# A change to a kernel

A Trainium2 kernel in raw Bass. Each change is traced through the code before it is run; then its result is given, and at the end why.

## The inputs

From the reference program:

~~~python
D_MODEL = 1024
BATCH = 1
SEQ = 512
DEPTH = 1
DEC_BATCH = 8
DEC_SEQ = 8
PAST_LEN = 4096
PAGE_SIZE = 128
N_HEADS = 8
HEAD_K = D_MODEL // N_HEADS
HEAD_V = D_MODEL // N_HEADS
QK_WIDTH = N_HEADS * HEAD_K
V_WIDTH = N_HEADS * HEAD_V
QKV_WIDTH = 2 * QK_WIDTH + V_WIDTH
SHORT_CONV = 4
CHUNK = 64
CONF_WIDTH = D_MODEL
CONF_KERNEL = 31
D_FF = 4 * D_MODEL
EPS = 1e-6
IN_WIDTH = QKV_WIDTH + 2 * N_HEADS + V_WIDTH + 2 * CONF_WIDTH + 2 * D_MODEL
kernel_name = 'hybrid_gdn_conformer_step'
_drawn_inputs = setup_inputs
def setup_inputs(seed: int = 0) -> dict:
    key = jax.random.key(seed)
    ks = jax.random.split(key, 24)
    nrm = jax.random.normal
    x_prompt = nrm(ks[0], (BATCH, SEQ, D_MODEL), jnp.float32)
    x_sample = nrm(ks[1], (DEC_BATCH, DEC_SEQ, D_MODEL), jnp.float32)
    state_delta = nrm(ks[2], (DEPTH, DEC_BATCH, N_HEADS, HEAD_K, HEAD_V), jnp.float32) * HEAD_K ** -0.5
    state_qkv_conv = nrm(ks[3], (DEPTH, DEC_BATCH, SHORT_CONV - 1, QKV_WIDTH), jnp.float32)
    state_conf_conv = nrm(ks[4], (DEPTH, DEC_BATCH, CONF_KERNEL - 1, CONF_WIDTH), jnp.float32)
    w_in = nrm(ks[5], (DEPTH, D_MODEL, IN_WIDTH), jnp.float32) * D_MODEL ** -0.5
    conv_qkv_w = nrm(ks[6], (DEPTH, SHORT_CONV, QKV_WIDTH), jnp.float32) * SHORT_CONV ** -0.5
    a_log = jnp.log(jax.random.uniform(ks[7], (DEPTH, N_HEADS), jnp.float32, 1.0, 16.0))
    dt = jnp.exp(jax.random.uniform(ks[8], (DEPTH, N_HEADS), jnp.float32, np.log(1e-3), np.log(1e-1)))
    dt_bias = dt + jnp.log(-jnp.expm1(-dt))
    delta_norm_g = 1.0 + 0.1 * nrm(ks[9], (DEPTH, HEAD_V), jnp.float32)
    conf_dw_w = nrm(ks[10], (DEPTH, CONF_KERNEL, CONF_WIDTH), jnp.float32) * CONF_KERNEL ** -0.5
    conf_dw_b = 0.02 * nrm(ks[11], (DEPTH, CONF_WIDTH), jnp.float32)
    conf_ln_g = 1.0 + 0.1 * nrm(ks[12], (DEPTH, CONF_WIDTH), jnp.float32)
    conf_ln_b = 0.02 * nrm(ks[13], (DEPTH, CONF_WIDTH), jnp.float32)
    w_out = nrm(ks[14], (DEPTH, D_MODEL, D_MODEL), jnp.float32) * D_MODEL ** -0.5
    g_pre_mix = 1.0 + 0.1 * nrm(ks[15], (DEPTH, D_MODEL), jnp.float32)
    g_post_mix = 1.0 + 0.1 * nrm(ks[16], (DEPTH, D_MODEL), jnp.float32)
    g_pre_ffn = 1.0 + 0.1 * nrm(ks[17], (DEPTH, D_MODEL), jnp.float32)
    g_post_ffn = 1.0 + 0.1 * nrm(ks[18], (DEPTH, D_MODEL), jnp.float32)
    w_up = nrm(ks[19], (DEPTH, D_MODEL, D_FF), jnp.float32) * D_MODEL ** -0.5
    w_down = nrm(ks[20], (DEPTH, D_FF, D_MODEL), jnp.float32) * D_FF ** -0.5
    return {'x_prompt': x_prompt, 'x_sample': x_sample,
            'state_delta': state_delta, 'state_qkv_conv': state_qkv_conv,
            'state_conf_conv': state_conf_conv,
            'w_in': w_in, 'conv_qkv_w': conv_qkv_w, 'a_log': a_log, 'dt_bias': dt_bias,
            'delta_norm_g': delta_norm_g, 'conf_dw_w': conf_dw_w, 'conf_dw_b': conf_dw_b,
            'conf_ln_g': conf_ln_g, 'conf_ln_b': conf_ln_b, 'w_out': w_out,
            'g_pre_mix': g_pre_mix, 'g_post_mix': g_post_mix, 'g_pre_ffn': g_pre_ffn,
            'g_post_ffn': g_post_ffn, 'w_up': w_up, 'w_down': w_down}
def setup_inputs(seed=0):
    import zlib
    import numpy as np
    out = dict(_drawn_inputs(seed))
    spreads = {}
    factors = {'conf_ln_b': 5.136}
    for name, (base, spread) in spreads.items():
        noise = np.random.default_rng([zlib.crc32(name.encode()), seed]).standard_normal(out[name].shape)
        drawn = base * np.exp(spread * noise) if base else spread * noise
        out[name] = jnp.asarray(drawn.astype(out[name].dtype))
    for name, factor in factors.items():
        out[name] = (out[name] * factor).astype(out[name].dtype)
    return out
~~~

## The kernel

This version passes the check below. Parts that the changes do not touch are left out, as marked.

~~~python
from contextlib import ExitStack
import numpy as np
import concourse.bass as bass
import concourse.mybir as mybir
F32 = mybir.dt.float32
F32R = mybir.dt.float32r
BF16 = mybir.dt.bfloat16
ACT = mybir.ActivationFunctionType
ALU = mybir.AluOpType
P = 128
D = 1024
H = 8
KB = D // P
SEQ = 512
NS, LS = 8, 8
SMP = NS * LS
TOK = SEQ + SMP
HALF = TOK // 2
# ... lines 19 to 26 left out
FFN_GROUPS = 4
# ... lines 28 to 30 left out
JOBS = FFN_JOB0 + FFN_GROUPS * 2 * H
RING = 4
LEVELS = 7
STEPS = LEVELS + 1
LEVELS_S = 3
STEPS_1 = 20
Z, GA, GB, CA, CB, Q, K, V = range(8)
# ... lines 38 to 43 stand in the diff
           ("lvl_s", LEVELS_S * SMP), ("strict", P), ("colm", NS * SMP), ("rowm", NS)]
OFF, _o = {}, 0
for _n, _w in _LAYOUT:
    OFF[_n] = (_o, _o + _w)
# ... lines 48 to 50 left out
PARAMS = ["pre_mix", "post_mix", "pre_ffn", "post_ffn", "ln_g", "ln_b", "delta_g"]
TAPW = 3 * QK_TAPS + CF_TAPS + 1
HALO = 3 * NS * (QK_TAPS - 1) + NS * (CF_TAPS - 1)
def build(nc, x_t, w_all, w_log, log_par, consts, params, taps, halos, s_in,
          y_out, s_prompt, s_sample, qkv_rows, conf_rows):
    with ExitStack() as ctx:
        def sb(name, width, dt=F32):
            return ctx.enter_context(nc.sbuf_tensor(name, [P, width], dt))
        def sem(name):
            return ctx.enter_context(nc.semaphore(name))
# ... lines 61 to 76 left out
        xt = nc.alloc_sbuf_tensor_at("xt", [P, KB, TOK], F32, offset=work_at)
# ... lines 78 to 80 left out
        def blocks(name, dt=F32):
            return ctx.enter_context(nc.sbuf_tensor(name, [P, KB, TOK], dt))
        in_hi, in_lo = blocks("in_hi", F32R), blocks("in_lo", F32R)
        o_a = blocks("o_a")
        gate = blocks("gate")
        conf = blocks("conf")
        raw = ctx.enter_context(nc.sbuf_tensor("raw", [P, RING, KB, P], F32))
        w_hi = ctx.enter_context(nc.sbuf_tensor("w_hi", [P, 2, KB, P], F32R))
        w_lo = ctx.enter_context(nc.sbuf_tensor("w_lo", [P, 2, KB, P], F32R))
# ... lines 90 to 99 left out
        csum = sb("csum", TOK)
        ps = ctx.enter_context(nc.psum_tensor("ps", [P, 8, 512], F32))
        mask_in = gate[:].rearrange("p k t -> p (k t)")[:, 0:CONSTS - WIDE]
        def con(nm, rows=P):
            a, b = OFF[nm]
            return cst[0:rows, a:b] if b <= WIDE else masks[0:rows, a - WIDE:b - WIDE]
# ... lines 106 to 111 left out
        def pcol(nm, k):
            a = PARAMS.index(nm) * KB + k
            return par[:, a:a + 1]
# ... lines 115 to 118 left out
        def g2(i):
            return ps[:, 4 + i:6 + i, 0:HALF]
        def two(ap):
            return ap.rearrange("p (a b) -> p a b", a=2)
# ... lines 123 to 136 left out
        def seqs(ap, first, width, start, n):
            return ap[:, first:first + NS * width].rearrange("p (s t) -> p s t", s=NS)[
                :, :, start:start + n]
        EXTS = (v["extq"], v["extk"], v["extv"])
        CONV = (v["qc"], v["kc"], v["vc"])
        G, GAM, EGAM, KOF, BETA = range(5)
# ... lines 143 to 149 stand in the diff
        y_stored = sem("y_stored")
        w_high, w_low, job_done = sem("w_high"), sem("w_low"), sem("job_done")
        act_read = sem("act_read")
        dve_read = sem("dve_read")
        in_ready = sem("in_ready")
        squares, sums, scale = sem("squares"), sem("sums"), sem("scale")
        x_scaled, high_ready = sem("x_scaled"), sem("high_ready")
# ... lines 157 to 180 left out
        ln_scale, ln_scaled, b_silu, b_gated = sem("ln_scale"), sem("ln_scaled"), sem("b_silu"), sem("b_gated")
        mixed = sem("mixed")
        y_sq, y_sum, ms_ps, ms_scale = sem("y_sq"), sem("y_sum"), sem("ms_ps"), sem("ms_scale")
        y_scaled, mid_ready = sem("y_scaled"), sem("mid_ready")
        mid_sq, ms2_ps, ms2_log = sem("mid_sq"), sem("ms2_ps"), sem("ms2_log")
        f_ready, f_high = sem("f_ready"), sem("f_high")
        out_sq, ms3_ps, var3, ms3_log = sem("out_sq"), sem("ms3_ps"), sem("var3"), sem("ms3_log")
        expo, out_scale, out_scaled, y_ready = sem("expo"), sem("out_scale"), sem("out_scaled"), sem("y_ready")
        def last(n):
            return isinstance(n, int) and n == H
        def first(n):
            return isinstance(n, int) and n == 0
        def jobs(n):
            return FIRST if first(n) else LAST if last(n) else MIDDLE
        def done_slot(n, j):
# ... lines 196 to 202 stand in the diff
            def weights(m, off, dst=None):
                j = 8 * m + off
                if not (isinstance(j, int) and j < RING):
                    sp.wait_ge(w_high, j - RING + 1)
                    sp.wait_ge(w_low, j - RING + 1)
# ... lines 208 to 223 stand in the diff
                    sp.dma_start(halo[:], halos[0]).then_inc(halo_landed, 16)
                for j in jobs(n):
                    weights(n, j + 2)
                if not last(n):
                    sp.wait_ge(halo_used, 4 * n + 4)
                    sp.dma_start(halo[:], halos[n + 1] if isinstance(n, int) else
                                 halos[bass.ds(n + 1, 1)].rearrange("a p c -> (a p) c")).then_inc(
                                     halo_landed, 16)
                    sp.wait_ge(crows_ready, n + 1)
                    sp.dma_start(conf_rows[n] if isinstance(n, int) else
                                 conf_rows[bass.ds(n, 1)].rearrange("a p c -> (a p) c"),
                                 c_rows[:]).then_inc(crows_stored, 16)
                if not first(n):
                    d = n - 1
                    sp.wait_ge(s_ready, TILES * n)
                    sp.dma_start(s_prompt[d] if isinstance(n, int) else
                                 s_prompt[bass.ds(d, 1)].rearrange("a p c -> (a p) c"),
                                 v["s"]).then_inc(states_stored, 16)
                    sp.wait_ge(ss_ready, n + 1)
                    sp.dma_start(s_sample[d] if isinstance(n, int) else
                                 s_sample[bass.ds(d, 1)].rearrange("a p c -> (a p) c"),
                                 v["ss"]).then_inc(states_stored, 16)
                if not last(n):
                    sp.wait_ge(qrows_ready, 3 * n + 3)
                    sp.dma_start(qkv_rows[n] if isinstance(n, int) else
                                 qkv_rows[bass.ds(n, 1)].rearrange("a p c -> (a p) c"),
                                 q_rows[:]).then_inc(qrows_stored, 16)
                    if not first(n):
                        sp.wait_ge(states_stored, 32 * n)
                    sp.dma_start(v["ss"], s_in[n] if isinstance(n, int) else
# ... lines 254 to 256 left out
            with sp.Fori(1, H) as n:
                phase(n)
            phase(H)
            sp.wait_ge(states_stored, 32 * H)
            for off in (5, 6, 7):
                weights(8, off)
            sp.wait_ge(head_out, H + 1)
            sp.dma_start(xt[:], x_t).then_inc(x_again, 16)
# ... lines 265 to 272 stand in the diff
            sp.wait_ge(qrows_stored, 16 * H)
        @block.tensor
        def _(pe):
            mm = nc.tensor.matmul
            def segment(m, off, i, hi, lo, waits=None, free=()):
                if i == 0:
                    pe.wait_ge(w_high, 8 * m + off + 1)
                    pe.wait_ge(w_low, 8 * m + off + 1)
                    for s_, n_ in free:
                        pe.wait_ge(s_, n_)
                w = off % 2
                for k in (2 * i, 2 * i + 1):
                    if waits:
                        pe.wait_ge(waits[0], waits[1] + k + 1)
                    for p3, (a, b) in enumerate(((w_hi, hi), (w_lo, hi), (w_hi, lo))):
                        for h in range(2):
                            r = mm(ps[:, 2 * w + h, 0:HALF], a[:, w, k],
                                   b[:, k, h * HALF:(h + 1) * HALF],
# ... lines 291 to 306 stand in the diff
                pe.wait_ge(log_zero, 1)
                for t in range(5):
                    n = P if t < TILES else SMP
                    for k in range(KB):
                        for part in (in_hi, in_lo):
                            r = mm(g(3)[0:n, 16 * t:16 * t + 16],
                                   part[:, k, P * t:P * t + n].bitcast(F32),
                                   wlog[:, 16 * k:16 * k + 16],
                                   start=k == 0 and part is in_hi, stop=k == KB - 1 and part is in_lo)
                r.then_inc(log_ps, 1)
                pe.wait_ge(log_dve, 4)
                for i, (a, b) in enumerate((("tri", "tri_s"), ("suf", "suf_s"))):
                    mm(g(2)[:, 64 * i:64 * i + 32], con(a), cols[:, 0:32], start=True, stop=True)
                    r = mm(g(2)[0:SMP, 64 * i + 32:64 * i + 40], con(b, SMP), cols[0:SMP, 32:40],
                           start=True, stop=True)
                r.then_inc(cum_ps, 1)
            def phase(n):
                gdn, proj = not first(n), not last(n)
                segs = 0
                for s in range(32):
                    if last(n):
                        if s in LAST_SEGS:
# ... lines 329 to 339 stand in the diff
                        continue
                    if s == 0:
                        pe.wait_ge(ss_ready, n)
                        pe.wait_ge(kq_sq, 2 * n - 1)
                        ones_sum(g2(0), v["gk"]).then_inc(kq_sums, 1)
                        pe.wait_ge(o_log, n)
                        pe.wait_ge(kq_sq, 2 * n)
                        ones_sum(g2(2), v["vt"]).then_inc(kq_sums, 1)
                    if s == 2:
                        pe.wait_ge(kq_scale, 4 * n)
                        pe.wait_ge(kq_ready, 2 * n - 1)
                        for c in range(TILES):
                            nc.tensor.transpose(tile(g(0), c), tile(v["kn"], c), con("ident"))
                        nc.tensor.transpose(g(2)[0:SMP, 0:P], sm(v["kn"], P), con("ident")).then_inc(k_tr, 1)
                        for c in range(TILES):
                            nc.tensor.transpose(tile(g(1), c), tile(v["vc"], c), con("ident"))
                        nc.tensor.transpose(g(3)[0:SMP, 0:P], sm(v["vc"], P), con("ident")).then_inc(v_tr, 1)
# ... lines 357 to 458 left out
                    if s == 30:
                        pe.wait_ge(um_ready, n)
                        pe.wait_ge(s_ready, TILES * n)
                        for q in range(2):
                            r = mm(g(q), smw(v["ko"]), v["um"][0:SMP, q * SEQ:(q + 1) * SEQ],
                                   start=True, stop=True)
                        r.then_inc(ss_ps, 1)
                    if s == 31:
                        pe.wait_ge(o_sq, n)
                        pe.wait_ge(o_read, 2 * n)
                        ones_sum(g2(2), v["gk"]).then_inc(o_sums, 1)
                    if last(n) and s == 18:
                        pe.wait_ge(csum_done, H + 1)
                        pe.wait_ge(act_read, 63)
                        ones_sum(job_ps(0), csum).then_inc(mu_ps, 1)
                    if last(n) and 21 <= s < 29:
                        k = s - 21
                        pe.wait_ge(xc_sq, k + 1)
                        ones_sum(job_ps(0), v[("c4", "extq")[k % 2]][:, 0:TOK], k == 0,
                                 k == KB - 1).then_inc(var_ps, 1)
            phase(0)
# ... lines 480 to 513 stand in the diff
            return (24 + d, 28 + d, 32) if first(n) else (4 + 3 * d // 2, 8 + 3 * d // 2, 12 + 3 * d // 2)
        def evac(n, s):
            for j, kind in jobs(n).items():
                if done_slot(n, j) + 1 == s:
# ... lines 518 to 520 left out
        def _(act):
            A = nc.scalar.activation
            def log_exp():
                act.preload_act_table_set("natural_log_exp_and_others")
            def split(m, off):
                act.wait_ge(raw_landed[off % RING], 32 * m + 16 * (off // RING) + 16)
                if not (isinstance(m, int) and 8 * m + off < 2):
# ... lines 528 to 545 stand in the diff
                lp = g(3)[:, 0:80].rearrange("p (t c) -> p t c", t=5)
                log_exp()
                act.wait_ge(log_landed, 32)
                A(sc[:, 160:168], lpar[:, H:2 * H], ACT.Exp)
# ... lines 550 to 554 left out
                A(sc[:, 80:120], sc[:, 40:80], ACT.Exp, scale=-1.0).then_inc(log_act, 1)
                act.wait_ge(log_act, 3)
                A(sc[:, 120:160], sc[:, 80:120], ACT.Ln, bias=1.0).then_inc(log_act, 1)
                act.wait_ge(log_dve, 5)
                A(cols[:, 80:120], g(2)[:, 0:40], ACT.Exp).then_inc(cols_ready, 1)
                A(cols[:, 120:160], g(2)[:, 64:104], ACT.Exp).then_inc(cols_ready, 1)
            def squares_kq(n):
                act.wait_ge(act_conv, 3 * n + 2)
                A(v["gk"][:, 0:TOK], v["kc"], ACT.Square).then_inc(kq_sq, 1)
                A(v["vt"][:, 0:TOK], v["qc"], ACT.Square).then_inc(kq_sq, 1)
            def phase(n):
                gdn = not first(n)
                if gdn:
                    log_exp()
                for s in range(33):
# ... lines 570 to 573 left out
                    if pos is not None:
                        act.wait_ge(job_done, 8 * n - 2 + pos)
                        src = job_ps((pos + 1) % 2)
                        if j == Z:
                            A(two(v["zs"]), src, ACT.Silu).then_inc(act_read, 1)
                        if j == GA:
                            act.wait_ge(gext_ready, n if last(n) else n + 1)
                            A(two(v["sig"]), src, ACT.Sigmoid).then_inc(act_read, 1)
# ... lines 582 to 651 left out
                    if s == 22:
                        act.wait_ge(kd_ps, n)
                        A(v["kn"][:, 0:SEQ], g(0), ACT.Copy, scale=-1.0).then_inc(kd_ready, 1)
                        A(sm(v["kn"], P), g(2)[:, 0:SMP], ACT.Copy, scale=-1.0).then_inc(kd_ready, 1)
                    if s in (22, 24, 26, 28):
                        c = (s - 22) // 2
                        act.wait_ge(u_ps, TILES * n - 3 + c)
                        A(tile(v["u"], c), g(1)[:, 0:P], ACT.Copy,
                          scale=hc[:, 5 * BETA + c:5 * BETA + c + 1]).then_inc(u_ready, 1)
                    if s == 25:
                        act.wait_ge(us_ps, n)
                        A(smw(v["u"]), g(2)[0:SMP, 0:P], ACT.Copy,
                          scale=hc[0:SMP, 5 * BETA + 4:5 * BETA + 5]).then_inc(us_ready, 1)
# ... lines 665 to 669 left out
                    if s == 29:
# ... lines 671 to 675 left out
                        src = o_a[:, n - 1] if isinstance(n, int) else \
                            o_a[:, bass.ds(n - 1, 1)].rearrange("p a b -> p (a b)")
                        act.nop(nofuse=True)
                        A(v["gk"][:, 0:TOK], src, ACT.Square).then_inc(o_sq, 1)
                    if s == 31:
                        log_exp()
                        act.wait_ge(o_sums, n)
                        A(two(v["at"]), g2(2), ACT.Ln, scale=1.0 / P, bias=con("eps")).then_inc(o_log, 1)
                        act.wait_ge(o_log, n + 1)
                        A(v["at"], v["at"], ACT.Exp, scale=-0.5).then_inc(o_scale, 1)
                        if not last(n):
                            squares_kq(n)
                    if last(n) and 20 <= s < 28:
# ... lines 689 to 691 left out
                            act.wait_ge(var_ps, k - 1)
                        A(v[("c4", "extq")[k % 2]][:, 0:TOK], conf[:, k], ACT.Square).then_inc(xc_sq, 1)
            phase(0)
# ... lines 695 to 700 stand in the diff
            act.wait_ge(ln_scale, 1)
            A(v["c31"], v["c31"], ACT.Exp, scale=-0.5).then_inc(ln_scale, 1)
            for k in range(KB):
                act.wait_ge(ln_scaled, k + 1)
                A(conf[:, k], conf[:, k], ACT.Silu, scale=pcol("ln_g", k),
                  bias=pcol("ln_b", k)).then_inc(b_silu, 1)
            for k in range(KB):
                act.wait_ge(mixed, k + 1)
                if k == 0:
# ... lines 710 to 716 stand in the diff
                if j >= 2:
                    act.wait_ge(y_sum, j - 1)
                A(v[("c4", "extq")[j % 2]][:, 0:TOK], gate[:, j], ACT.Square).then_inc(y_sq, 1)
            log_exp()
            act.wait_ge(ms_ps, 1)
            A(two(v["c31"]), g2(0), ACT.Ln, scale=1.0 / D, bias=con("eps")).then_inc(ms_scale, 1)
            act.wait_ge(ms_scale, 1)
            A(v["c31"], v["c31"], ACT.Exp, scale=-0.5).then_inc(ms_scale, 1)
# ... lines 725 to 758 stand in the diff
            A(gate[:, 3], gate[:, 3], ACT.Ln, scale=1.0 / D, bias=con("eps")).then_inc(ms3_log, 1)
            act.wait_ge(expo, 1)
            A(gate[:, 4], gate[:, 4], ACT.Exp, scale=-1.0).then_inc(out_scale, 1)
        @block.vector
        def _(dve):
            ve = nc.vector
            def tt(out, a, b, op):
                return ve.tensor_tensor(out, a, b, op)
            def stt(out, a, s_, b, op0, op1):
                return ve.scalar_tensor_tensor(out=out, in0=a, scalar=s_, in1=b, op0=op0, op1=op1)
# ... lines 769 to 773 left out
            ve.memset(csum[:], 0.0).then_inc(csum_done, 1)
            dve.sem_inc(ss_ready, 1)
            dve.sem_inc(head_out, 1)
# ... lines 777 to 789 stand in the diff
                sc = v["gk"]
                r3 = lambda ap: ap.rearrange("p (t h) -> p t h", t=5)
                dve.wait_ge(log_ps, 1)
                lp = g(3)[:, 0:80].rearrange("p (t c) -> p t c", t=5)
                tt(r3(sc[:, 0:40]), lp[:, :, H:2 * H], lpar[:, 0:H].unsqueeze(1).to_broadcast([P, 5, H]),
                   ALU.add).then_inc(log_dve, 1)
                dve.wait_ge(log_act, 4)
                dve.wait_ge(log_dve, 1)
                stt(sc[:, 200:240], sc[:, 0:40], 0.0, sc[:, 120:160], ALU.max, ALU.add).then_inc(log_dve, 1)
                dve.wait_ge(log_dve, 2)
                stt(r3(cols[:, 0:40]), r3(sc[:, 200:240]), -1.0,
# ... lines 801 to 807 left out
            def conf_taps(h, a, b):
                ge = v["gext"]
                out_s = v["c31"][:, SEQ:TOK].rearrange("p (s t) -> p s t", s=NS)
                for t in range(a, b):
                    w = ct[:, t:t + 1]
                    if t == 0:
                        ve.tensor_scalar(v["c31"][:, 0:SEQ], ge[:, 0:SEQ], w, None, ALU.mult).then_inc(conv31, 1)
# ... lines 815 to 817 left out
                    stt(v["c31"][:, 0:SEQ], ge[:, t:t + SEQ], w, v["c31"][:, 0:SEQ], ALU.mult,
                        ALU.add).then_inc(conv31, 1)
# ... lines 820 to 822 left out
            def qkv_conv(n, i, a, b):
                e, c4 = EXTS[i], v["c4"]
                out_s = c4[:, SEQ:TOK].rearrange("p (s t) -> p s t", s=NS)
                if a == 0:
                    dve.wait_ge(act_read, 8 * n + (3 if first(n) else -2) + i)
# ... lines 828 to 931 left out
            def convolutions(n, s):
                gdn, proj = not first(n), not last(n)
# ... lines 934 to 961 left out
            def phase(n):
                gdn = not first(n)
                if gdn:
                    if isinstance(n, int):
                        src = cols[:].rearrange("p (a h) -> p a h", h=H)[:, :, n - 1:n]
                    else:
                        src = cols[:].rearrange("p (a h) -> p a h", h=H)[:, :, bass.ds(n - 1, 1)]
                    dve.wait_ge(cols_ready, 2)
                    ve.tensor_copy(hc[:].unsqueeze(2), src).then_inc(hc_ready, 1)
                for s in range(32):
                    if not gdn or s < 1:
                        convolutions(n, s)
                    if first(n) and s == 20:
                        logits()
                    if last(n) and 20 <= s < 28:
# ... lines 977 to 979 left out
                        tt(conf[:, k], conf[:, k], csum[:], ALU.subtract).then_inc(xc_ready, 1)
                    if gdn:
# ... lines 982 to 984 left out
                if first(n):
                    qkv_conv(n, 2, 0, QK_TAPS)
            phase(0)
            with dve.Fori(1, H) as n:
                phase(n)
            phase(H)
            dve.wait_ge(ln_scale, 2)
# ... lines 992 to 998 stand in the diff
                    tt(in_lo[:, k - 1], conf[:, k - 1], in_hi[:, k - 1].bitcast(F32),
                       ALU.subtract).then_inc(in_ready, 1)
            dve.wait_ge(high_ready, 16)
            tt(in_lo[:, 7], conf[:, 7], in_hi[:, 7].bitcast(F32), ALU.subtract).then_inc(in_ready, 1)
            dve.wait_ge(mixed, 8)
            for k in range(KB):
                ve.memset(o_a[:, k], 0.0).then_inc(dve_read, 1)
            dve.wait_ge(ms_scale, 2)
            dve.wait_ge(x_again, 16)
# ... lines 1008 to 1015 stand in the diff
                    dve.wait_ge(high_ready, 16 + k)
                    stt(in_lo[:, k - 1], conf[:, k - 1], pcol("pre_ffn", k - 1),
                        in_hi[:, k - 1].bitcast(F32), ALU.mult, ALU.subtract).then_inc(in_ready, 1)
            dve.wait_ge(high_ready, 24)
            stt(in_lo[:, 7], conf[:, 7], pcol("pre_ffn", 7), in_hi[:, 7].bitcast(F32),
                ALU.mult, ALU.subtract).then_inc(in_ready, 1)
            def group(gr):
                for j in range(8):
                    dve.wait_ge(act_read, 8 * gr + 73 + j)
                    tt(f_tmp[:, 2 + j % 2], f_tmp[:, j % 2], f_tmp[:, j % 2], ALU.mult).then_inc(f_square, 1)
                    dve.wait_ge(f_square, 8 * gr + 3 + j)
                    dve.wait_ge(f_high, 8 * gr + 1 + j)
                    tt(f_lo[:, j], f_tmp[:, 2 + j % 2], f_hi[:, j].bitcast(F32),
                       ALU.subtract).then_inc(f_ready, 1)
                for j in range(8):
                    dve.wait_ge(job_done, 16 * gr + 81 + j)
                    tt(two(o_a[:, j]), two(o_a[:, j]), job_ps(j % 2), ALU.add).then_inc(dve_read, 1)
            with dve.Fori(0, FFN_GROUPS) as gr:
                group(gr)
            dve.wait_ge(ms2_log, 2)
            dve.wait_ge(ms3_ps, 1)
            tt(two(gate[:, 3]), g2(2), two(gate[:, 2]), ALU.mult).then_inc(var3, 1)
# ... lines 1038 to 1044 stand in the diff
                    ALU.add).then_inc(y_ready, 1)
        @block.gpsimd
        def _(pool):
            gp = nc.gpsimd
            def tt(out, a, b, op):
                return gp.tensor_tensor(out, a, b, op)
            def split(m, off):
                pool.wait_ge(w_high, 8 * m + off + 1)
# ... lines 1053 to 1059 stand in the diff
                cr = c_r[(l - 1) % 2]
                if l == 3:
                    pool.wait_ge(c_tr, n)
                if l > 3:
                    pool.wait_ge(x_ps, LEVELS * n - 10 + l)
                if l == STEPS:
                    r = tt(pr(v["db"]), pr(v["at"]), bc(con("strict")), ALU.mult)
# ... lines 1067 to 1071 left out
            def phase(n):
                gdn, proj = not first(n), not last(n)
                if gdn:
                    pool.wait_ge(hc_ready, n)
                    tt(pr(v["dm"]), bc(con("tri")), hcol(G), ALU.mult)
                    tt(sm(v["dm"]), con("tri_s", SMP), hcol_s(G, SMP), ALU.mult).then_inc(gtri_ready, 1)
                    tt(pr(v["qk"]), bc(con("big")), hcol(GAM), ALU.add)
                    tt(sm(v["qk"]), con("big_s", SMP), hcol_s(GAM, SMP), ALU.add).then_inc(gm_ready, 1)
                for s in range(33):
# ... lines 1081 to 1084 left out
                    if j == GA:
                        pool.wait_ge(act_read, 8 * n - 2 + pos)
                        tt(v["zs"], v["zs"], v["sig"], ALU.mult).then_inc(zs_ready, 1)
# ... lines 1088 to 1126 left out
                    if gdn and s == 13:
                        pool.wait_ge(conf_ready, n)
                        if isinstance(n, int):
                            src = conf[:, n - 1]
                        else:
                            src = conf[:, bass.ds(n - 1, 1)].rearrange("p a b -> p (a b)")
                        pool.wait_ge(csum_done, n)
                        tt(csum[:], csum[:], src, ALU.add).then_inc(csum_done, 1)
# ... lines 1135 to 1140 left out
                    if s == 6:
                        pool.wait_ge(c_ready, STEPS * n - 7)
                        tt(pr(u_r), bc(con("ident")), pr(c_r[0].bitcast(F32)), ALU.subtract)
                        tt(v["us"][0:SMP], con("ident", SMP)[:, 0:SMP], c_s[0][0:SMP], ALU.subtract).then_inc(u0_ready, 1)
# ... lines 1145 to 1151 left out
                    if s == 19:
                        pool.wait_ge(t_ready, LEVELS * n)
                        tt(pr(v["um"]), pr(t_r.bitcast(F32)), bc(con("ident")), ALU.subtract).then_inc(tmi_ready, 1)
                    if s == 22:
                        pool.wait_ge(kd_ready, 2 * n)
                        tt(v["um"][:, 0:NS * SMP].rearrange("p (q t) -> p q t", q=NS),
                           sm(v["kn"], P).unsqueeze(1).to_broadcast([P, NS, SMP]),
                           con("colm").rearrange("p (q t) -> p q t", q=NS), ALU.mult).then_inc(kdm_ready, 1)
                    if s == 26:
                        pool.wait_ge(us_ready, n)
                        tt(v["um"][0:SMP, :].rearrange("p (q c) -> p q c", q=NS),
                           smw(v["u"]).unsqueeze(1).to_broadcast([SMP, NS, P]),
                           con("rowm", SMP).unsqueeze(2).to_broadcast([SMP, NS, P]),
# ... lines 1165 to 1168 left out
                           v["ss"].rearrange("p (q c) -> p q c", q=NS),
                           v["eg"][:, SEQ + LS - 1:TOK:LS].unsqueeze(2).to_broadcast([P, NS, P]),
                           ALU.mult).then_inc(ss_decayed, 1)
            phase(0)
# ... lines 1173 to 1183 stand in the diff
                    pool.wait_ge(y_sum, j)
# ... lines 1185 to 1206 stand in the diff
                        if j:
                            pool.wait_ge(out_sum, j)
                            tt(gate[:, 5], gate[:, 5], src, ALU.add).then_inc(out_sum, 1)
                        else:
                            gp.tensor_copy(gate[:, 5], src).then_inc(out_sum, 1)
# ... lines 1212 to 1217 stand in the diff
    same = a // LS == b // LS
    out = np.zeros((P, CONSTS), np.float32)
    def put(nm, value, at=0):
# ... lines 1221 to 1248 left out
_OUTS = [("y", (P, KB, TOK)), ("s_prompt", (H, P, P)), ("s_sample", (H, P, NS * P)),
         ("qkv_rows", (H, P, 81)), ("conf_rows", (H, P, 9 * (CF_TAPS - 1)))]
def kernel(x_prompt, x_sample, state_delta, state_qkv_conv, state_conf_conv, w_in, conv_qkv_w,
# ... lines 1252 to 1271 left out
    for gr in range(FFN_GROUPS):
# ... lines 1273 to 1303 left out
    y, sp, ss, qr, cr = (np.asarray(res[k + "_out"]) for k, _ in _OUTS)
# ... lines 1305 to 1311 left out
~~~

## The check

Each version is built for the chip and then run in the instruction-level simulator with its race detector on. The run must end, and the outputs must be finite and agree with the reference within bounds. A version can fail by a data race, a semaphore race, a deadlock, NaN or inf, wrong values, a read of memory that it has not written, or a refusal by the build. The simulator fills memory that was never written with NaN and refuses most reads of bytes that still belong to an earlier tile.

## Change 1, to the kernel above

~~~diff
--- before.py
+++ after.py
@@ -38,6 +38,8 @@
 FIRST = {3: CA, 4: CB, 5: Q, 6: K, 7: V}
 MIDDLE = {0: Q, 1: K, 2: V, 3: CA, 4: CB, 5: Z, 6: GA, 7: GB}
 LAST = {0: Z, 1: GA, 2: GB}
+POOL_BLOCKS = (5, 6, 7)
+STORE_ORDER = (0, 1, 5, 2, 3, 6, 4, 7)
 LAST_SEGS = (0, 3, 6, 8, 10, 12, 14, 16, 18, 21, 24, 27)
 _LAYOUT = [("ident", P), ("ones", P), ("tri", P), ("suf", P), ("tri_s", SMP), ("suf_s", SMP),
            ("eps", 1), ("eps128", 1), ("big", P), ("big_s", SMP), ("lvl", LEVELS * P),
@@ -143,7 +145,7 @@
         c_s = (v["cs0"], v["cs1"])
         u_all = v["dm"]
         raw_landed = [sem(f"raw_landed{r}") for r in range(RING)]
-        consts_landed, x_landed, taps_landed = sem("consts_landed"), sem("x_landed"), sem("taps_landed")
+        consts_landed, x_landed, taps_landed = sem("consts_landed"), [sem(f"x_landed{i}") for i in range(KB // 2)], sem("taps_landed")
         log_landed, halo_landed, ss_landed = sem("log_landed"), sem("halo_landed"), sem("ss_landed")
         x_again = sem("x_again")
         states_stored, crows_stored, qrows_stored = sem("states_stored"), sem("crows_stored"), sem("qrows_stored")
@@ -196,7 +198,9 @@
             return (8, 16, 27)[j] if last(n) else 4 * j + 3
         mid_sum, out_sum = sem("mid_sum"), sem("out_sum")
         o_log, f_square, tmi_ready = sem("o_log"), sem("f_square"), sem("tmi_ready")
-        masks_landed = sem("masks_landed")
+        masks_landed, x_scaled_p, pair_sums = sem("masks_landed"), sem("x_scaled_p"), sem("pair_sums")
+        y_scaled_p, y_ready_p, out_scaled_p = sem("y_scaled_p"), sem("y_ready_p"), sem("out_scaled_p")
+        b_gated_d, out_gained_p = sem("b_gated_d"), sem("out_gained_p")
         block = ctx.enter_context(nc.Block())
         @block.sync
         def _(sp):
@@ -208,16 +212,17 @@
                 sp.dma_start(raw[:, off % RING], w_all[j] if isinstance(j, int) else
                              w_all[bass.ds(j, 1)].rearrange("a p k c -> p (a k) c")).then_inc(
                                  raw_landed[off % RING], 16)
-            sp.dma_start(xt[:, 0:4], x_t[:, 0:4]).then_inc(x_landed, 16)
-            sp.dma_start(xt[:, 4:8], x_t[:, 4:8]).then_inc(x_landed, 16)
+            for k in range(0, KB, 2):
+                sp.dma_start(xt[:, k:k + 2], x_t[:, k:k + 2]).then_inc(x_landed[k // 2], 16)
             sp.dma_start(cst[:], consts[:, 0:WIDE]).then_inc(consts_landed, 16)
             sp.dma_start(par[:], params).then_inc(consts_landed, 16)
-            weights(0, 0)
+            for j in range(2):
+                weights(0, j)
             sp.dma_start(tap[:], taps).then_inc(taps_landed, 16)
             sp.dma_start(mask_in, consts[:, WIDE:CONSTS]).then_inc(masks_landed, 16)
             sp.dma_start(lpar[:], log_par).then_inc(log_landed, 16)
             sp.dma_start(wlog[:], w_log).then_inc(log_landed, 16)
-            for j in range(1, 5):
+            for j in range(2, 5):
                 weights(0, j)
             def phase(n):
                 if first(n):
@@ -265,8 +270,11 @@
             with sp.Fori(9, 9 + 2 * FFN_GROUPS) as m:
                 for off in range(8):
                     weights(m, off)
-            for k in range(KB):
-                sp.wait_ge(y_ready, k + 1)
+            for k in STORE_ORDER:
+                if k in POOL_BLOCKS:
+                    sp.wait_ge(y_ready_p, POOL_BLOCKS.index(k) + 1)
+                else:
+                    sp.wait_ge(y_ready, k + 1)
                 sp.dma_start(y_out[:, k], o_a[:, k]).then_inc(y_stored, 16)
             sp.wait_ge(y_stored, 16 * KB)
             sp.wait_ge(crows_stored, 16 * H)
@@ -291,16 +299,30 @@
                                    start=k == 0 and p3 == 0, stop=k == KB - 1 and p3 == 2)
                 if i == 3:
                     r.then_inc(job_done, 1)
+            def pair(m, hi, lo, ready, free):
+                pe.wait_ge(w_high, 8 * m + 2)
+                pe.wait_ge(w_low, 8 * m + 2)
+                if free:
+                    pe.wait_ge(act_read, free)
+                for k in range(KB):
+                    pe.wait_ge(in_ready, ready + k + 1)
+                    for w in range(2):
+                        for p3, (a, b) in enumerate(((w_hi, hi), (w_lo, hi), (w_hi, lo))):
+                            for h in range(2):
+                                r = mm(ps[:, 2 * w + h, 0:HALF], a[:, w, k],
+                                       b[:, k, h * HALF:(h + 1) * HALF],
+                                       start=k == 0 and p3 == 0, stop=k == KB - 1 and p3 == 2)
+                        if k == KB - 1:
+                            r.then_inc(job_done, 1)
             def ones_sum(dst, src, start=True, stop=True):
                 for h in range(2):
                     r = mm(dst[:, h], con("ones"), src[:, h * HALF:(h + 1) * HALF],
                            start=start, stop=stop)
                 return r
             pe.wait_ge(consts_landed, 32)
-            for k in range(KB):
-                if k % 2 == 0:
-                    pe.wait_ge(squares, k // 2 + 1)
-                r = ones_sum(g2(0), conf[:, k], k == 0, k == KB - 1)
+            for k in range(0, KB, 2):
+                pe.wait_ge(pair_sums, k // 2 + 1)
+                r = ones_sum(g2(0), conf[:, k], k == 0, k == KB - 2)
             r.then_inc(sums, 1)
             def logits():
                 pe.wait_ge(log_landed, 32)
@@ -329,11 +351,12 @@
                             i = LAST_SEGS.index(s)
                             segment(n, i // 4 - 3, i % 4, in_hi, in_lo,
                                     free=[(act_read, 8 * n + i // 4 - 4)])
-                    elif s >= 12 or gdn:
+                    elif first(n) and s == 12:
+                        pair(0, in_hi, in_lo, 0, None)
+                    elif gdn or s >= 20:
                         j = s // 4
-                        fr = [] if first(n) and j <= 4 else [(act_read, 8 * n + j - 4)]
-                        w_ = (in_ready, 0) if first(n) and j == 3 else None
-                        segment(n, j - 3, s % 4, in_hi, in_lo, waits=w_, free=fr)
+                        fr = [(act_read, 8 * n + j - 4)]
+                        segment(n, j - 3, s % 4, in_hi, in_lo, free=fr)
                     if first(n) and s == 19:
                         logits()
                     if not gdn:
@@ -480,34 +503,38 @@
             with pe.Fori(1, H) as n:
                 phase(n)
             phase(H)
-            for j in range(8):
+            pe.wait_ge(ln_scale, 1)
+            pair(8, in_hi, in_lo, 8, 64)
+            for j in range(2, 8):
                 for i in range(4):
-                    free = [(act_read, 64 + j - 1)] if j else [(ln_scale, 1)]
-                    segment(8, j, i, in_hi, in_lo, waits=(in_ready, 8) if j == 0 else None, free=free)
+                    segment(8, j, i, in_hi, in_lo, free=[(act_read, 64 + j - 1)])
             pe.wait_ge(y_sum, 8)
             ones_sum(g2(0), csum).then_inc(ms_ps, 1)
             def group(gr, tail=False):
                 m = 2 * gr + 9
-                for j in range(8):
+                if first(gr):
+                    pair(9, in_hi, in_lo, 16, 72)
+                for j in range(2 if first(gr) else 0, 8):
                     free = [(dve_read, 8 * gr + 7 + j)] if j < 2 else [(act_read, 8 * gr + 72 + j - 1)]
                     for i in range(4):
-                        segment(m, j, i, in_hi, in_lo, waits=(in_ready, 16) if j == 0 else None, free=free)
+                        segment(m, j, i, in_hi, in_lo, free=free)
                 for j in range(8):
                     free = [(act_read, 8 * gr + 79 + j)] if j < 2 else [(dve_read, 8 * gr + 8 + j - 1)]
                     for i in range(4):
                         segment(m + 1, j, i, f_hi, f_lo, waits=(f_ready, 8 * gr) if j == 0 else None, free=free)
-            pe.wait_ge(act_read, 72)
-            with pe.Fori(0, FFN_GROUPS - 1) as gr:
+                    if tail and j == 0:
+                        pe.wait_ge(mid_sum, 8)
+                        ones_sum(g2(0), csum).then_inc(ms2_ps, 1)
+            group(0)
+            with pe.Fori(1, FFN_GROUPS - 1) as gr:
                 group(gr)
-            pe.wait_ge(mid_sum, 8)
-            ones_sum(g2(0), csum).then_inc(ms2_ps, 1)
-            group(FFN_GROUPS - 1)
+            group(FFN_GROUPS - 1, tail=True)
             pe.wait_ge(out_sum, 8)
             ones_sum(g2(2), gate[:, 5]).then_inc(ms3_ps, 1)
         def split_off(n, s):
             if last(n):
                 return {0: -2, 9: -1, 17: 0}.get(s)
-            if s % 4 or s == 32 or (first(n) and s < 12):
+            if s % 4 or s == 32 or (first(n) and s < 16):
                 return None
             return s // 4 - 2
         def conv_slots(n, d):
@@ -528,18 +555,19 @@
                     act.wait_ge(job_done, 8 * m + off - 1)
                 nc.scalar.copy(w_hi[:, off % 2], raw[:, off % RING]).then_inc(w_high, 1)
             act.sem_inc(o_log, 1)
-            act.wait_ge(x_landed, 32)
             for k in range(4):
+                act.wait_ge(x_landed[k], 16)
                 A(conf[:, 2 * k:2 * k + 2], xt[:, 2 * k:2 * k + 2], ACT.Square).then_inc(squares, 1)
             act.wait_ge(consts_landed, 32)
-            split(0, 0)
+            for j in range(2):
+                split(0, j)
             log_exp()
             act.wait_ge(sums, 1)
             A(two(v["c31"]), g2(0), ACT.Ln, scale=1.0 / D, bias=con("eps")).then_inc(scale, 1)
             act.wait_ge(scale, 1)
             A(v["c31"], v["c31"], ACT.Exp, scale=-0.5).then_inc(scale, 1)
             for k in range(KB):
-                act.wait_ge(x_scaled, k + 1)
+                act.wait_ge(x_scaled_p if k % 2 else x_scaled, k // 2 + 1)
                 A(in_hi[:, k], o_a[:, k], ACT.Copy, scale=pcol("pre_mix", k)).then_inc(high_ready, 1)
             def logits():
                 sc = v["gk"]
@@ -695,6 +723,7 @@
             with act.Fori(1, H) as n:
                 phase(n)
             phase(H)
+            split(8, 1)
             log_exp()
             act.wait_ge(var_ps, 8)
             A(two(v["c31"]), job_ps(0), ACT.Ln, scale=1.0 / D, bias=con("eps")).then_inc(ln_scale, 1)
@@ -710,7 +739,7 @@
                     act.wait_ge(job_done, 64)
                 A(in_hi[:, k], conf[:, k], ACT.Copy).then_inc(high_ready, 1)
             for j in range(8):
-                split(8, j + 1)
+                split(8, j + 2)
                 act.wait_ge(job_done, 65 + j)
                 A(two(gate[:, j]), job_ps(j % 2), ACT.Copy).then_inc(act_read, 1)
                 act.wait_ge(act_read, 65 + j)
@@ -725,34 +754,34 @@
             for k in range(KB):
                 act.wait_ge(mid_ready, k + 1)
                 A(in_hi[:, k], conf[:, k], ACT.Copy, scale=pcol("pre_ffn", k)).then_inc(high_ready, 1)
-            for k in range(KB):
-                if k >= 2:
-                    act.wait_ge(mid_sum, k - 1)
-                A(v[("sig", "zs")[k % 2]], conf[:, k], ACT.Square).then_inc(mid_sq, 1)
             def group(gr, tail=False):
                 m = 2 * gr + 9
                 for j in range(8):
-                    split(m, j + 1)
+                    split(m, j + 2)
                     act.wait_ge(job_done, 16 * gr + 73 + j)
                     act.wait_ge(f_square, 8 * gr + j + 1)
                     A(two(f_tmp[:, j % 2]), job_ps(j % 2), ACT.Relu).then_inc(act_read, 1)
                     act.wait_ge(act_read, 8 * gr + 73 + j)
                     A(f_hi[:, j], f_tmp[:, j % 2], ACT.Square).then_inc(f_high, 1)
+                    if tail:
+                        if j >= 2:
+                            act.wait_ge(mid_sum, j - 1)
+                        A(v[("sig", "zs")[j % 2]], conf[:, j], ACT.Square).then_inc(mid_sq, 1)
                 for j in range(8):
-                    if not (tail and j == 7):
-                        split(m + 1, j + 1)
+                    if not (tail and j >= 6):
+                        split(m + 1, j + 2)
+                    if tail and j == 2:
+                        log_exp()
+                        act.wait_ge(ms2_ps, 1)
+                        A(two(gate[:, 1]), g2(0), ACT.Ln, scale=1.0 / D, bias=con("eps")).then_inc(ms2_log, 1)
+                        act.wait_ge(ms2_log, 1)
+                        A(gate[:, 2], gate[:, 1], ACT.Exp, scale=-2.0).then_inc(ms2_log, 1)
                     if tail:
                         act.wait_ge(dve_read, 8 * gr + 9 + j)
-                        if j >= 2:
-                            act.wait_ge(out_sum, j - 1)
+                        act.wait_ge(out_sum if j >= 2 else mid_sum, j - 1 if j >= 2 else 7 + j)
                         A(v[("sig", "zs")[j % 2]], o_a[:, j], ACT.Square).then_inc(out_sq, 1)
             with act.Fori(0, FFN_GROUPS - 1) as gr:
                 group(gr)
-            log_exp()
-            act.wait_ge(ms2_ps, 1)
-            A(two(gate[:, 1]), g2(0), ACT.Ln, scale=1.0 / D, bias=con("eps")).then_inc(ms2_log, 1)
-            act.wait_ge(ms2_log, 1)
-            A(gate[:, 2], gate[:, 1], ACT.Exp, scale=-2.0).then_inc(ms2_log, 1)
             group(FFN_GROUPS - 1, tail=True)
             log_exp()
             act.wait_ge(var3, 1)
@@ -777,13 +806,17 @@
             dve.sem_inc(zs_ready, 1)
             dve.sem_inc(f_square, 2)
             dve.wait_ge(consts_landed, 32)
+            for k in range(0, KB, 2):
+                dve.wait_ge(squares, k // 2 + 1)
+                tt(conf[:, k], conf[:, k], conf[:, k + 1], ALU.add).then_inc(pair_sums, 1)
             dve.wait_ge(scale, 2)
-            for k in range(KB):
-                tt(o_a[:, k], xt[:, k], v["c31"], ALU.mult).then_inc(x_scaled, 1)
-            for k in range(KB):
-                dve.wait_ge(high_ready, k + 1)
-                stt(in_lo[:, k], o_a[:, k], pcol("pre_mix", k), in_hi[:, k].bitcast(F32),
-                    ALU.mult, ALU.subtract).then_inc(in_ready, 1)
+            for k in range(KB + 1):
+                if k < KB and k % 2 == 0:
+                    tt(o_a[:, k], xt[:, k], v["c31"], ALU.mult).then_inc(x_scaled, 1)
+                if k:
+                    dve.wait_ge(high_ready, k)
+                    stt(in_lo[:, k - 1], o_a[:, k - 1], pcol("pre_mix", k - 1),
+                        in_hi[:, k - 1].bitcast(F32), ALU.mult, ALU.subtract).then_inc(in_ready, 1)
             dve.wait_ge(masks_landed, 16)
             ve.tensor_copy(masks[:], mask_in)
             def logits():
@@ -992,7 +1025,12 @@
             for k in range(KB):
                 tt(conf[:, k], conf[:, k], v["c31"], ALU.mult).then_inc(ln_scaled, 1)
             for k in range(KB):
-                dve.wait_ge(b_gated, k + 1)
+                if k % 2:
+                    dve.wait_ge(b_gated, k // 2 + 1)
+                else:
+                    dve.wait_ge(b_silu, k + 1)
+                    tt(conf[:, k], conf[:, k], gate[:, k], ALU.mult).then_inc(b_gated_d, 1)
+                    dve.wait_ge(b_gated_d, k // 2 + 1)
                 tt(conf[:, k], conf[:, k], o_a[:, k], ALU.add).then_inc(mixed, 1)
                 if k:
                     dve.wait_ge(high_ready, 8 + k)
@@ -1008,8 +1046,11 @@
             dve.wait_ge(act_read, 72)
             dve.wait_ge(job_done, 72)
             for k in range(KB):
-                tt(gate[:, k], gate[:, k], v["c31"], ALU.mult).then_inc(y_scaled, 1)
-                dve.wait_ge(y_scaled, k + 1)
+                if k == 0:
+                    tt(gate[:, k], gate[:, k], v["c31"], ALU.mult).then_inc(y_scaled, 1)
+                    dve.wait_ge(y_scaled, 1)
+                else:
+                    dve.wait_ge(y_scaled_p, k)
                 stt(conf[:, k], gate[:, k], pcol("post_mix", k), xt[:, k], ALU.mult,
                     ALU.add).then_inc(mid_ready, 1)
                 if k:
@@ -1038,7 +1079,7 @@
             dve.wait_ge(ms3_log, 1)
             stt(gate[:, 4], gate[:, 3], 0.5, gate[:, 1], ALU.mult, ALU.add).then_inc(expo, 1)
             dve.wait_ge(out_scale, 1)
-            for k in range(KB):
+            for k in range(KB - len(POOL_BLOCKS)):
                 tt(o_a[:, k], o_a[:, k], gate[:, 4], ALU.mult).then_inc(out_scaled, 1)
                 dve.wait_ge(out_scaled, k + 1)
                 stt(o_a[:, k], o_a[:, k], pcol("post_ffn", k), conf[:, k], ALU.mult,
@@ -1053,7 +1094,11 @@
                 tt(w_lo[:, off % 2], raw[:, off % RING], w_hi[:, off % 2].bitcast(F32),
                    ALU.subtract).then_inc(w_low, 1)
             pool.wait_ge(consts_landed, 32)
-            split(0, 0)
+            for j in range(2):
+                split(0, j)
+            pool.wait_ge(scale, 2)
+            for k in range(1, KB, 2):
+                tt(o_a[:, k], xt[:, k], v["c31"], ALU.mult).then_inc(x_scaled_p, 1)
             def bc(ap):
                 return ap.unsqueeze(1).to_broadcast([P, TILES, P])
             def level(n, l):
@@ -1173,11 +1218,12 @@
             with pool.Fori(1, H) as n:
                 phase(n)
             phase(H)
-            for k in range(KB):
+            split(8, 1)
+            for k in range(1, KB, 2):
                 pool.wait_ge(b_silu, k + 1)
                 tt(conf[:, k], conf[:, k], gate[:, k], ALU.mult).then_inc(b_gated, 1)
             for j in range(8):
-                split(8, j + 1)
+                split(8, j + 2)
                 pool.wait_ge(y_sq, j + 1)
                 src = v[("c4", "extq")[j % 2]][:, 0:TOK]
                 if j:
@@ -1185,22 +1231,24 @@
                     tt(csum[:], csum[:], src, ALU.add).then_inc(y_sum, 1)
                 else:
                     gp.tensor_copy(csum[:], src).then_inc(y_sum, 1)
-            pool.wait_ge(ms_ps, 1)
-            for k in range(KB):
-                pool.wait_ge(mid_sq, k + 1)
-                src = v[("sig", "zs")[k % 2]]
-                if k:
-                    pool.wait_ge(mid_sum, k)
-                    tt(csum[:], csum[:], src, ALU.add).then_inc(mid_sum, 1)
-                else:
-                    gp.tensor_copy(csum[:], src).then_inc(mid_sum, 1)
+            pool.wait_ge(ms_scale, 2)
+            for k in range(1, KB):
+                tt(gate[:, k], gate[:, k], v["c31"], ALU.mult).then_inc(y_scaled_p, 1)
             def group(gr, tail=False):
                 m = 2 * gr + 9
                 for j in range(8):
-                    split(m, j + 1)
+                    split(m, j + 2)
+                    if tail:
+                        pool.wait_ge(mid_sq, j + 1)
+                        src = v[("sig", "zs")[j % 2]]
+                        if j:
+                            pool.wait_ge(mid_sum, j)
+                            tt(csum[:], csum[:], src, ALU.add).then_inc(mid_sum, 1)
+                        else:
+                            gp.tensor_copy(csum[:], src).then_inc(mid_sum, 1)
                 for j in range(8):
-                    if not (tail and j == 7):
-                        split(m + 1, j + 1)
+                    if not (tail and j >= 6):
+                        split(m + 1, j + 2)
                     if tail:
                         pool.wait_ge(out_sq, j + 1)
                         src = v[("sig", "zs")[j % 2]]
@@ -1212,6 +1260,14 @@
             with pool.Fori(0, FFN_GROUPS - 1) as gr:
                 group(gr)
             group(FFN_GROUPS - 1, tail=True)
+            pool.wait_ge(out_scale, 1)
+            for i, k in enumerate(POOL_BLOCKS):
+                tt(o_a[:, k], o_a[:, k], gate[:, 4], ALU.mult).then_inc(out_scaled_p, 1)
+                pool.wait_ge(out_scaled_p, i + 1)
+                gp.tensor_scalar(o_a[:, k], o_a[:, k], pcol("post_ffn", k), None,
+                                 ALU.mult).then_inc(out_gained_p, 1)
+                pool.wait_ge(out_gained_p, i + 1)
+                tt(o_a[:, k], o_a[:, k], conf[:, k], ALU.add).then_inc(y_ready_p, 1)
 def shape_constants():
     i, j = np.indices((P, P))
     a, b = np.indices((SMP, SMP))
~~~

### Trace

1. Hunks in order.
   - Constants `POOL_BLOCKS`, `STORE_ORDER`.
   - `x_landed` becomes four semaphores, and seven new ones are added.
   - SP loads x in four pieces, and `weights(0,1)` moves before taps.
   - The y stores are reordered.
   - PE gains `pair` on banks 0-3, and the first sum reads only even `conf` blocks.
   - `phase(0)` uses `pair` at s=12. `pair(8)` and `pair(9)` appear later.
   - The mid sum moves into the tail group.
   - `split_off` starts at s=16. ACT splits two jobs ahead.
   - The mid squares and ms2 move into the tail.
   - DVE adds square pairs and shares work on `o_a`, `conf`, `gate` and the final blocks with Pool.

2. Start, squares. ACT waits `x_landed[k]` 16 for k=0..3, one DMA each, then writes `conf[:,2k:2k+2]` and increments `squares`. DVE waits `squares` 1,2,3,4, writes conf 0,2,4,6 and increments `pair_sums`. PE waits 1..4, with start at k=0 and stop at k=6=KB-2. All eight squares enter the sum once. `sums` follows.

3. Scaling x. Even blocks come from DVE (`x_scaled` 1..4), odd ones from Pool after `scale` 2 (`x_scaled_p` 1..4). ACT waits k//2+1: k=0→1 on DVE, k=1→1 on Pool, k=7→4 on Pool. DVE at k=2 writes o_a[2], then waits `high_ready` 2, which needs Pool's o_a[1]. Pool does not wait for DVE here, so there is no cycle. At k=8 only the wait 8 and in_lo[7] remain. Pool's read of `xt` is behind ACT's four landing waits through `scale`.

4. Could a later write over the `xt` region meet Pool's new reads? DVE passes `high_ready` 8, which ACT gives only after `x_scaled_p` 4, and PE needs `in_ready` 8. The printed later writers sit behind one of these. Any unprinted wait on `x_scaled` above 4 is not visible and is not assumed.

5. `pair(0)` waits `w_high` and `w_low` 2. ACT and Pool each split jobs 0 and 1 at the start; no slot wait is needed for indices below 2. SP sends both first, while `weights(0,4)` needs counts of 1. Inside the pair, w=0 uses banks 0,1 and w=1 banks 2,3, each bank with its own start at k=0,p3=0 and its stop at k=7,p3=2. Interleaved groups lie in different banks, so no start clears another's bits. `job_done` becomes 1, then 2. The Trainium skill's TensorE page says matmuls complete in program order, so count 1 means slot 0 of the weights is free.

6. After the pair in phase 0: s=13..19 issue no segment, and s=20 gives job 2 with `act_read` 1. ACT `split_off` at s=16 gives 2, waiting `job_done` 1. Then s=20,24,28 give 3,4,5, and phase 1 at s=0 gives -2, job 6. No job is skipped. For middle phases the condition and wait are unchanged.

7. End of phase 8. Jobs 61,62,63 raise `job_done` to 64, with splits up to job 64 at s=17. The new `split(8,1)` is job 65 and waits `job_done` 64, reached at s=27. Its raw data is sent by `weights(7,9)`. Pool's copy waits `w_high` 66. SP's `weights(8,5)` waits 66 on both, now met sooner. PE waits `ln_scale` 1 (ACT has read the variance in banks 0,1) and `act_read` 64 (job 63 read from banks 2,3). So banks 0-3 are free for `pair(8)`.

8. Two-ahead splits. `split(8,j+2)` waits `job_done` 65+j: job j is done, and its slot is (j+2)%2=j%2. At j=7 it makes job 73, so `pair(9)` meets `w_high` 74. PE's j=2 waits `act_read` 65, the reader of job 64's banks. In group 3, first half offsets run 2..9, second half 2..7, with the last two skipped, so jobs end at 16*8+7=135. Raw loads for J need splits only up to J-4, so no ring cycle appears.

9. Gating. DVE handles even k after `b_silu` k+1, then waits its own `b_gated_d` k//2+1. Odd k waits Pool's `b_gated` k//2+1: k=1→1, k=7→4. The writer of `gate` for GB is unprinted; nothing printed contradicts the read.

10. Mid. Pool waits `ms_scale` 2, after having waited `y_sq` 8, then scales gate 1..7. DVE does gate[0] itself and waits `y_scaled_p` k for k=1..7. The removed `ms_ps` wait protected `csum`; `ms_scale` 2 comes after ACT's `ms_ps` 1, and the rewriting is much later. `in_hi` is overwritten only after DVE's `job_done` 72.

11. `group(0)` on PE: `first(0)` is true, so `pair(9,…,16,72)` runs. `act_read` 72 replaces the removed wait, and the old `dve_read` 7,8 came from memsets. j=2 waits `act_read` 73. `Fori(1,3)` gives gr=1,2 and `first` is False for a register. Then group 3. ACT and Pool run 0..2 and 3: the same four groups.

12. Tail, first half. ACT writes sig/zs for j, with j≥2 waiting `mid_sum` j-1, the reader of j-2. Pool waits `mid_sq` j+1 and adds with `mid_sum` j. Pool has already split job j+2, so PE is not starved. Could sig/zs share bytes with `f_tmp`, live here? In the passing code ACT wrote `f_tmp[:,0]` for job 72 with no wait on Pool's last `mid_sum`, so overlap of that block with either would already race. The layout of the other blocks is left out, so nothing is concluded from it.

13. Tail, second half. PE finishes job (m+1,0), then waits `mid_sum` 8, which rests on first-half work only. `ones_sum` writes banks 4,5, whose earlier reader gave `ms_scale`. ACT at j=2 waits for job (m+1,2) and `ms2_ps`, both already reachable. out_sq j=0 waits `mid_sum` 7, j=1 waits 8: exactly the readers of sig and zs. j=2 waits `out_sum` 1, which Pool gives at j=0. gate[1], gate[2] and gate[5] were last read before `mid_ready` 8.

14. Final. DVE finishes k=0..4, Pool 5,6,7. `out_scale` follows `expo`, which follows all DVE additions into `o_a`; Pool saw `out_sq` 8. The three Pool steps wait on their own counts. Operands are SBUF fp32 and `pcol` is [P,1]; no PSUM is touched. SP waits y_ready 1,2, p1, 3,4, p2, 5, p3: all reachable, eight stores, 128.

15. Weighing: no printed line gives a race, a cycle or an altered value beyond rounding. The riskiest new access is the square written to sig/zs inside the tail group; `act.wait_ge(mid_sum, j - 1)` and the `7 + j` wait order its reuse. What remains open is the unprinted layout and unprinted waits. The forecast is a pass.

Verdict before the run: it passes the check (chance of passing: 83 in 100).

### Result

The version passed the check.

## Why change 1 passed

A near version failed with a semaphore race:

~~~text
SemaphoreRace: Activation (I-4810) waits for semaphore $105 x_landed >= 16, which can be met by SP (I-56) (incremented it to 16) and also by SP (I-59) (incremented it to 64): on hardware the wait may pass after either.
~~~

From that version to this one:

~~~diff
--- before.py
+++ after.py
@@ -146,5 +146,5 @@
         u_all = v["dm"]
         raw_landed = [sem(f"raw_landed{r}") for r in range(RING)]
-        consts_landed, x_landed, taps_landed = sem("consts_landed"), sem("x_landed"), sem("taps_landed")
+        consts_landed, x_landed, taps_landed = sem("consts_landed"), [sem(f"x_landed{i}") for i in range(KB // 2)], sem("taps_landed")
         log_landed, halo_landed, ss_landed = sem("log_landed"), sem("halo_landed"), sem("ss_landed")
         x_again = sem("x_again")
@@ -214,5 +214,5 @@
                                  raw_landed[off % RING], 16)
             for k in range(0, KB, 2):
-                sp.dma_start(xt[:, k:k + 2], x_t[:, k:k + 2]).then_inc(x_landed, 16)
+                sp.dma_start(xt[:, k:k + 2], x_t[:, k:k + 2]).then_inc(x_landed[k // 2], 16)
             sp.dma_start(cst[:], consts[:, 0:WIDE]).then_inc(consts_landed, 16)
             sp.dma_start(par[:], params).then_inc(consts_landed, 16)
@@ -557,5 +557,5 @@
             act.sem_inc(o_log, 1)
             for k in range(4):
-                act.wait_ge(x_landed, 16 * k + 16)
+                act.wait_ge(x_landed[k], 16)
                 A(conf[:, 2 * k:2 * k + 2], xt[:, 2 * k:2 * k + 2], ACT.Square).then_inc(squares, 1)
             act.wait_ge(consts_landed, 32)
~~~

The easiest place to break was the split x load. Four DMAs from one queue are in flight together, and ACT starts on block pair 0 before the others land. The lines that keep it right are `.then_inc(x_landed[k // 2], 16)` and `act.wait_ge(x_landed[k], 16)`: each semaphore has one DMA, so 16 can only mean that this pair landed.

The near version put all four on one `x_landed` and waited `16 * k + 16`. Its message says the wait for 16 can be met by SP (I-56), at 16, and also by SP (I-59), at 64; likely these are the first and the last of the four loads. The rule is in the message and in the Trainium skill's DMA page: a DMA's increment of 16 is made of separate engine completions, completion is not FIFO per issuing engine, and two DMAs in flight on one semaphore can fill each other's count. The kernel before the change also had two DMAs on one semaphore, but waited once for the total, 32, which only both can reach.

The other new sharing holds by printed waits: `x_scaled_p`, `y_scaled_p`, `b_gated_d`, and `mid_sum` 7 and 8 before sig and zs are reused.

The trace in hindsight. The forecast was right. Step 2 decided it with "one DMA each", though it did not say what a shared count would do, and step 15 ranked the sig/zs reuse as riskier than the load. Recounted: `pair(8)` needs 66 splits and `pair(9)` 74; the last split is job 135; the stores total 128. Steps 4, 9 and 12 left doubts on unprinted lines: later writers over `xt`, the GB writer of `gate`, and the layout of sig, zs and `f_tmp`. The pass settles these for the checker; the chip was not run.

To carry over. When a load is split so that a consumer can start on the first piece, check that each partial wait has a semaphore of its own, or that every increment it does not count is ordered after the wait or after the increments it counts; a semaphore shared by DMAs without such an order supports only a wait for the total of all of them.
